# A change to a kernel

A Trainium2 kernel in raw Bass. Each change is traced through the code before it is run; then its result is given, and at the end why.

## The inputs

From the reference program:

~~~python
D_MODEL = 1024
BATCH = 1
SEQ = 512
DEPTH = 2
N_HEADS = 16
HEAD_DIM = 64
A_HEADS = 8
B_HEADS = 8
MOBA_BLOCK = 256
MOBA_TOPK = 3
MOBA_Q_CHUNK = 64
IDX_HEADS = 16
IDX_DIM = 64
DSA_TOPK_MAX = 256
DSA_Q_CHUNK = 128
DILATED_PATTERNS = ((128, 1), (512, 4), (2048, 16))
REL_BUCKETS = 32
REL_MAX_DIST = 128
D_FF = 2816
CONV_WIDTH = 3
RMS_EPS = 1e-6
DEPTH_2 = 1
CTX_LEN = 256
GRID_W = 64
BRANCH_WIDTH = 512
N_BRANCH = 3
A_KV_HEADS = 2
WINDOW = 128
B_KV_HEADS = 2
C_HEADS = 4
C_DK = 128
C_DV = 128
CHUNK = 64
BLOCK = 128
CONV_W = 3
ROPE_THETA = 10000.0
AXIS_ROPE_DIM = HEAD_DIM // 2
N_MOD = 6
EPS = 1e-6
NEG_BIG = -1e30
PROJ_SIZES = (A_HEADS * HEAD_DIM, A_KV_HEADS * HEAD_DIM, A_KV_HEADS * HEAD_DIM,
              B_HEADS * HEAD_DIM, B_KV_HEADS * HEAD_DIM, B_KV_HEADS * HEAD_DIM,
              C_HEADS * C_DK, C_HEADS * C_DK, C_HEADS * C_DK, C_HEADS * C_DV, C_HEADS * C_DV,
              N_BRANCH * D_MODEL)
PROJ_WIDTH = sum(PROJ_SIZES)
def setup_inputs(seed=0):
    out = dict(first_inputs(seed))
    for name, value in second_inputs(seed + 1).items():
        if name != "x":
            out[name + "_2"] = value
    return out
def setup_inputs(seed=0):
    import zlib
    import numpy as np
    out = dict(_drawn_inputs(seed))
    spreads = {}
    factors = {'idx_k_norm': 4.696,
     'attn_norm': 2.96,
     'final_norm': 2.809,
     'ctx_2': 4.4,
     'b_mod_2': 2.826,
     'norm_mix_2': 7.284,
     'norm_ffn_2': 9.971,
     'sink_a_2': 8.0,
     'qn_b_2': 8.0,
     'kn_b_2': 8.0,
     'gn_c_2': 8.0,
     'b_dw_2': 23.633}
    for name, (base, spread) in spreads.items():
        noise = np.random.default_rng([zlib.crc32(name.encode()), seed]).standard_normal(out[name].shape)
        drawn = base * np.exp(spread * noise) if base else spread * noise
        out[name] = jnp.asarray(drawn.astype(out[name].dtype))
    for name, factor in factors.items():
        out[name] = (out[name] * factor).astype(out[name].dtype)
    return out
~~~

## The kernel

This version passes the check below. Parts that the changes do not touch are left out, as marked.

~~~python
import math
from contextlib import ExitStack
import numpy as np
import concourse.bass as bass
from concourse import mybir
F = mybir.dt.float32
R = mybir.dt.float32r
U8 = mybir.dt.uint8
ALU = mybir.AluOpType
ACT = mybir.ActivationFunctionType
AX = mybir.AxisListType
S = 512
# ... lines 13 to 16 left out
CTX = 256
# ... lines 18 to 26 left out
for _name, _n in (("attn0", 8), ("attn1", 8), ("ffn0", 8), ("ffn1", 8), ("final", 8), ("mix2", 8), ("ffn2", 8),
# ... lines 28 to 75 left out
    def up(self, step, by=1):
        self.n += by
        self.value[step] = self.n
        return self.sem, by
    def at(self, step):
        return self.sem, 0 if self.counting else self.value[step]
# ... lines 82 to 89 left out
        self.do, self.seen = do, {}
    def wait_ge(self, sem, value):
        if self.seen.get(id(sem), 0) < value:
            self.do.wait_ge(sem, value)
            self.seen[id(sem)] = value
def build(nc, t, out):
    ctx = ExitStack()
    with ctx:
        build_in(nc, t, out, ctx)
def build_in(nc, t, out, ctx):
    signals = []
    def signal(name):
        signals.append(Signal(ctx.enter_context(nc.semaphore(name))))
        return signals[-1]
    def several(name, n):
        return [signal(f"{name}{i}") for i in range(n)]
    base0 = (nc.sbuf_base + 63) // 64 * 64
    top = [base0]
    def sb(name, shape, dt=F, at=None):
# ... lines 109 to 116 left out
        return nc.alloc_sbuf_tensor_at(name, list(shape), dt, offset=off)
    psum = ctx.enter_context(nc.psum_tensor("psum", [128, 4096], F))
    ps = [psum[:, i * 1024:i * 1024 + 1024] for i in range(4)]
    bank = [psum[:, i * 512:i * 512 + 512] for i in range(8)]
# ... lines 121 to 180 left out
    hcH = sb("hcH", [128, KD, CTX], R)
    hcL = sb("hcL", [128, KD, CTX], R)
    mixed2 = sb("mixed2", [128, 8, S])
    yc_at = top[0]
    yc = sb("yc", [128, 4, S])
    mark3 = top[0]
    zc = [sb(f"zc{i}", [128, 768]) for i in range(2)]
    vc = sb("vc", [128, 768])
    qts = [sb("qt0", [128, S])]
    mark4 = top[0]
    SP = sb("SP", [128, 2, 2, 769])
    PU_at = top[0]
    PU = sb("PU", [128, 12, 128])
    aqT = sb("aqT", [128, 4, S])
    bqT = sb("bqT", [128, 4, S])
    akT, bkT = [sb(f"{x}kT", [128, 768], at=yc_at + 2048 + 3072 * i) for i, x in enumerate("ab")]
# ... lines 197 to 200 left out
    nothing = sb("nothing", [128, 768])
# ... lines 202 to 214 left out
    qts.append(sb("qt1", [128, S]))
    E4 = sb("E4", [128, 4, 4, 128])
    Z = [in_blocks(ssum[:, :]), in_blocks(hf[1][:, :])]
# ... lines 218 to 227 left out
    gt, tmp = sq, hf
    top[0] = mark1
    mH, mL = sb("mH", [128, KD, S], R), sb("mL", [128, KD, S], R)
    def state(d, c):
        n_ = 4 * d + c
        return st8[n_ // 3][:, n_ % 3, :]
    def mask(n_):
        return lmask[n_ // 8][:, n_ % 8:n_ % 8 + 1, :].to_broadcast([128, 4, 128])
    def C(name, a=0, b=None):
        lo, hi = CN[name]
        return cn[:, lo + a:(hi if b is None else lo + b)]
    def M(name, a=0, b=None):
        lo, hi = SM[name]
        return sm[:, lo + a:(hi if b is None else lo + b)]
    ident = C("ident")
    d_x, d_cn, d_sm = several("d_x", 4), signal("d_cn"), signal("d_sm")
    d_raw = several("d_raw", NR)
    d_rel, d_oh, d_mrow, d_toep = signal("d_rel"), signal("d_oh"), signal("d_mrow"), signal("d_toep")
    d_tm, d_mod = several("d_tm", 4), several("d_mod", 4)
    d_ctx, d_rope, d_band, d_dec, d_lm, d_out = (signal(f"d_{x}") for x in ("ctx", "rope", "band", "dec", "lm", "out"))
    w_hi, w_lo, gemm = signal("w_hi"), signal("w_lo"), signal("gemm")
    ev_a, ev_v = signal("ev_a"), signal("ev_v")
    eps_s, x_s, sq_s, ss_v, ss_p, tot = (signal(x) for x in ("eps_s", "x_s", "sq_s", "ss_v", "ss_p", "tot"))
    rs_ln, rs_s, hf_s, hh_s, hs_s, hl_v, hl_p = (
        signal(x) for x in ("rs_ln", "rs_s", "hf_s", "hh_s", "hs_s", "hl_v", "hl_p"))
    tab, tab_v = signal("tab"), signal("tab_v")
    ik_sq, ik_mm, ik_ln, ik_rs, ik_k, ik_t, ik_w = (
# ... lines 255 to 261 stand in the diff
    sg2, sgv = signal("sg2"), signal("sgv")
    d_c, mo_c, mo_v = several("d_c", 2), signal("mo_c"), signal("mo_v")
    bl, rr_mm, rr_v, rr_a = signal("bl"), signal("rr_mm"), signal("rr_v"), signal("rr_a")
    rp_mm, rp_u, rp_c, rp_d = (signal(x) for x in ("rp_mm", "rp_u", "rp_c", "rp_d"))
    hn_s, hn_mm, hn_ln, hn_rs, hn_x = (signal(x) for x in ("hn_s", "hn_mm", "hn_ln", "hn_rs", "hn_x"))
    t6_mm, t6_c = signal("t6_mm"), signal("t6_c")
    g_k, g_fa, g_fv, g_fe, g_lt, g_lh, g_ll = (signal("g_" + x) for x in ("k", "fa", "fv", "fe", "lt", "lh", "ll"))
    g_kt, g_cu, g_e, g_kd, g_dc, g_E, g_kv, g_st = (
        signal("g_" + x) for x in ("kt", "cu", "e", "kd", "dc", "E", "kv", "st"))
    g_zi, g_zm, g_cp, g_qa, g_w1, g_w2, g_pm, g_o = (
        signal("g_" + x) for x in ("zi", "zm", "cp", "qa", "w1", "w2", "pm", "o"))
    g_ty, g_tz = signal("g_ty"), signal("g_tz")
    y_h, y_lv, y_lp, m_g, m_v, m_p, m_h, m_l, fin_s = (
        signal(x) for x in ("y_h", "y_lv", "y_lp", "m_g", "m_v", "m_p", "m_h", "m_l", "fin_s"))
    units = weight_units()
    at = {u: n for n, u in enumerate(units)}
    def size(n):
        name = units[n][0]
        return KTS[name], (16 if name == "wi" else 128)
    def flat_of(buf, n):
        kt, nc_ = size(n)
        return buf[n % 3][:, :kt * nc_]
    def tiles_of(buf, n):
        return flat_of(buf, n).rearrange("p (k c) -> p k c", k=size(n)[0])
    def low_at(n):
        return w_lo.at(n)
    def sp_raw(sp, n):
# ... lines 289 to 292 left out
    def ac_high(ac, n):
        if n < len(units):
            ac.wait_ge(*d_raw[n % NR].at(n))
            if n >= NH:
                ac.wait_ge(*gemm.at(n - NH))
            ac.do.activation(flat_of(wHb, n), flat_of(rawb, n), ACT.Copy).then_inc(*w_hi.up(n))
# ... lines 299 to 303 left out
    def pe_steps(pe, n, parts, group):
        H, L, kt = tiles_of(wHb, n), tiles_of(wLb, n), size(n)[0]
        pe.wait_ge(*low_at(n))
        for k in range(kt):
            for high, low, o, ready in parts:
                ready(k)
                pe.do.matmul(o, H[:, k, :], high(k), start=k == 0, stop=False)
                pe.do.matmul(o, H[:, k, :], low(k), start=False, stop=False)
                ins = pe.do.matmul(o, L[:, k, :], high(k), start=False, stop=k == kt - 1)
            if k == kt - 1:
                ins.then_inc(*gemm.up(n))
            if k % group == group - 1:
                yield
    def pe_unit(pe, n, *parts):
        for _ in pe_steps(pe, n, parts, size(n)[0]):
# ... lines 319 to 325 left out
    def h_part(pe, z, o):
        high, low, ready = norm_ready(pe, z, (hH, hL))
        return high, low, o, ready
    def c_part(pe, o):
        high, low, ready = norm_ready(pe, "ctx", (hcH, hcL))
        return high, low, o, ready
    def ac_square(ac, z, k, x):
        dst = ssum if k == 0 else sq[k % 2]
        if k >= 3:
            ac.wait_ge(*(ss_v if z == "attn0" else ss_p).at((z, k - 2)))
        ac.do.activation(dst[:, :x.shape[1]], x, ACT.Square).then_inc(*sq_s.up((z, k)))
# ... lines 337 to 371 left out
    def ac_norm(ac, z, n, dH, shift=None):
        for k in range(KD):
            h = hf[k % 2][:, :n]
            ac.wait_ge(*hf_s.at((z, k)))
            if shift is None:
                ac.do.activation(dH(k), h, ACT.Copy).then_inc(*hh_s.up((z, k)))
                continue
# ... lines 379 to 417 left out
    def ac_begin(ac):
# ... lines 419 to 421 left out
        for n in range(3):
            ac_high(ac, n)
# ... lines 424 to 443 left out
    class Unit:
        def __init__(self, layer, u, name, index, kind, c, half=0):
            self.layer, self.u, self.n, self.kind, self.c, self.half = layer, u, at[name, index], kind, c, half
            self.name, self.index = name, index
# ... lines 448 to 460 left out
    def evicted(x):
# ... lines 462 to 467 left out
        return ev_a.at(x.n)
    def layer_order(a):
# ... lines 470 to 473 left out
        else:
            out_ = [("ticks", 80)]
            for n in range(24):
                out_ += [("ticks", 1), ("index", n), ("ticks", 1)] + ([("keep", 1)] if n >= 8 else [])
# ... lines 478 to 483 left out
    def follow(a, ticks, steps, index=None, keep=None):
        for what, n in layer_order(a):
# ... lines 486 to 490 left out
            elif what == "index" and index is not None:
                index(n)
# ... lines 493 to 498 left out
    def pe_fill(pe, layer):
        def turn(x):
            pe.wait_ge(*ev_a.at(x.n))
            for i in range(4):
                ins = pe.do.transpose(x.bank[:, i * 128:i * 128 + 128], hf[x.c % 2][:, i * 128:i * 128 + 128], ident)
            ins.then_inc(*vt_mm.up((layer, x.c)))
# ... lines 505 to 508 left out
        for x in fill[layer]:
# ... lines 510 to 516 left out
            else:
                part = h_part(pe, f"attn{layer}", x.bank[0:16, :] if x.kind == "wi" else x.bank)
            before_ = fill[layer][x.u - 1] if x.u else x
            for i, _ in enumerate(pe_steps(pe, x.n, [part], 1)):
# ... lines 521 to 524 left out
                yield
    def ac_fill(ac, layer):
        def turn(x):
# ... lines 528 to 530 left out
            ac.do.activation(vR[:, x.c % 3, :, :], in_blocks(x.bank), ACT.Copy).then_inc(*vt_c.up((layer, x.c)))
        for x in fill[layer]:
            before_ = fill[layer][x.u - 1] if x.u else x
            for i in range(x.ticks):
                if i == 3 and before_.kind == "v":
                    turn(before_)
                if i < x.ticks - 1:
                    yield
            if x.kind == "wi":
                ac.wait_ge(*gemm.at(x.n))
                ac.do.activation(turned(wit[0:16, :]), in_blocks(x.bank[0:16, :]), ACT.Copy,
                                 scale=0.25).then_inc(*ev_a.up(x.n))
            elif x.kind == "qi":
                if x.c % 2:
                    ac.wait_ge(*gemm.at(x.n))
                    ac.do.activation(turned(qi(x.c)), in_blocks(x.bank), ACT.Copy).then_inc(*ev_a.up(x.n))
                elif x.c == 0:
                    ac_index_key(ac)
            elif x.kind == "v":
# ... lines 550 to 552 left out
                ac.do.activation(hf[x.c % 2][:], x.bank, ACT.Copy).then_inc(*ev_a.up(x.n))
            elif x.kind in "qk":
# ... lines 555 to 557 left out
                if x.kind == "q":
                    ac.do.activation(turned(qT[:, x.c % 3, :]), in_blocks(x.bank), ACT.Copy,
                                     scale=-0.125).then_inc(*ev_a.up(x.n))
                else:
                    ac.do.activation(kT[:, x.c % 3, :], x.bank, ACT.Copy).then_inc(*ev_a.up(x.n))
            ac_high(ac, x.n + 3)
# ... lines 564 to 569 left out
            yield
    def ve_fill(ve, layer):
        for x in fill[layer]:
            for i in range(x.ticks):
                if i == x.ticks // 2 and x.u:
                    ve_low(ve, fill[layer][x.u - 1].n + 3)
                if i < x.ticks - 1:
                    yield
# ... lines 578 to 589 left out
            yield
    def sp_fill(sp, layer):
        for x in fill[layer]:
            for i in range(x.ticks):
                if i == x.ticks // 2 and x.u:
                    sp_raw(sp, fill[layer][x.u - 1].n + 6)
                if i < x.ticks - 1:
                    yield
            if x.u == len(fill[layer]) - 1:
                sp_raw(sp, x.n + 6)
            yield
    def qi(c):
        return (qiA, qiB)[c // 4][:, c % 4, :]
    def pe_index_key(pe):
        pe.wait_ge(*ik_sq.at(0))
        pe.do.matmul(bank[6], C("blk"), sq[0][:], start=True, stop=True).then_inc(*ik_mm.up(0))
        pe.wait_ge(*ev_a.at(at["wi", 0]))
        pe.wait_ge(*tab_v.at(1))
        for i in range(4):
            ins = pe.do.transpose(bank[5][:, i * 16:i * 16 + 16], wit[0:16, i * 128:i * 128 + 128],
                                  C("ident", 0, 16)[0:16, :])
        ins.then_inc(*ik_t.up(0))
# ... lines 612 to 629 left out
    def pe_index(pe, n):
        i, c, W = index_item(n)
        pe.wait_ge(*ik_k.at(0))
        pe.wait_ge(*(ev_v, ev_a)[c % 2].at(at["we", 1 + c]))
# ... lines 634 to 639 left out
        for u in range(2):
            r0 = 64 * u
            ins = pe.do.matmul(bank[4 + 2 * (n % 2) + u][:, :W], qi(c)[r0:r0 + 64, i * 128:i * 128 + 128],
                               kiT[r0:r0 + 64, :W], start=True, stop=True)
        ins.then_inc(*sc_mm.up(n))
    def ac_index(ac, n):
        W = index_item(n)[2]
# ... lines 647 to 651 left out
    def ve_index(ve, n):
# ... lines 653 to 655 left out
        for u in range(2):
            h = 2 * c + u
            w_ = wiR[:, i, h:h + 1]
            if h == 0:
                ve.do.tensor_scalar(sco[i][:], rl[:, n % 2, u, :W], w_, None, ALU.mult).then_inc(*sc_acc.up((n, u)))
            else:
                ve.wait_ge(*sc_acc.at((n, 0) if u else (n - 1, 1)))
                ve.do.scalar_tensor_tensor(sco[i][:], rl[:, n % 2, u, :W], w_, sco[i][:], ALU.mult,
                                           ALU.add).then_inc(*sc_acc.up((n, u)))
        if c == 7:
            ve.wait_ge(*sc_acc.at((n, 1)))
            ve.wait_ge(*d_cn.at(0))
            ve.do.tensor_tensor(sco[i][:, W - 128:W], sco[i][:, W - 128:W], C("causal"),
                                ALU.add).then_inc(*tk_s.up((i, "c")))
    def ve_keep(ve):
        for i in range(1, 4):
            ve.wait_ge(*tk_s.at((i, "c")))
            for r_ in range(KEEP // 8):
                if r_:
                    ve.wait_ge(*tk_s.at((i, r_ - 1, "r")))
                ve.do.max(m8[:], sco[i][:]).then_inc(*tk_s.up((i, r_, "m")))
                ve.wait_ge(*tk_s.at((i, r_, "m")))
                ve.do.match_replace(sco[i][:], m8[:], sco[i][:], LOW).then_inc(*tk_s.up((i, r_, "r")))
                yield
            ve.wait_ge(*tk_s.at((i, KEEP // 8 - 1, "r")))
            ve.do.tensor_scalar(sco[i][:], sco[i][:], -2e38, BIG, ALU.is_gt, ALU.mult).then_inc(*tk_s.up(i))
            yield
    wide_n = 32
    def wide_at(s):
        return s // 16, s % 16 // 4, s % 4
    def wide_parts(s, u):
        g, _, i = wide_at(s)
        if g:
            blocks, runs = ([0, 1, 2, 3, 4, 5], [4, 2]) if u == 0 else ([4, 5, 0, 1, 2, 3], [2, 4])
# ... lines 690 to 696 stand in the diff
        every = [(u, k) for u in range(2) for k in range(len(wide_parts(s, u)[0]))]
        return [every[n:n + 4] for n in range(0, len(every), 4)]
    wide_turns = [(s, n) for s in range(wide_n) for n in range(len(wide_groups(s)))]
    def v_rows(g, b):
        return (avR, bvR)[g][b // 3][:, b % 3, :]
    def pe_wide_turn(pe, s, n):
        k = wide_turns.index((s, n))
        if k >= 2:
            pe.wait_ge(*at_c.at(("wide", *wide_turns[k - 2])))
        pe.wait_ge(*at_p.at(("wide", s, 1)))
        for e, (u, x) in enumerate(wide_groups(s)[n]):
            c_ = 1 + 128 * x
            ins = pe.do.transpose(bank[5 + k % 2][:, e * 128:e * 128 + 128], SP[:, s % 2, u, c_:c_ + 128], ident)
        ins.then_inc(*at_t.up(("wide", s, n)))
    def pe_wide(pe):
        for s in range(wide_n + 2):
            if s < wide_n:
                g, c, i = wide_at(s)
                if s:
                    pe.wait_ge(*at_m.at(("wide", s - 1, 1)))
                pe.wait_ge(*rp_d.at(("q", g, c)))
                pe.wait_ge(*rp_d.at(("k", g)))
                if g:
                    pe.wait_ge(*hn_x.at(("kc", 1)))
                else:
                    pe.wait_ge(*ev_a.at((at["win", 4], "ctx")))
                done = [0, 0]
                for r in range(len(wide_parts(s, 0)[2])):
                    for u in range(2):
# ... lines 726 to 738 stand in the diff
                g, c, i = wide_at(q)
                if i == 0 and q:
                    pe.wait_ge(*at_fh.at(("wide", q // 4 - 1)))
                pe.wait_ge(*t6_c.at((g, 0)))
                pe.wait_ge(*t6_c.at((g, 1)))
                pe.wait_ge(*at_c.at(("wide", q, len(wide_groups(q)) - 1)))
                parts = [wide_parts(q, u)[0] for u in range(2)]
                nb = len(parts[0])
                for k in range(nb):
                    for u in range(2):
                        c0 = 64 * u
                        ins = pe.do.matmul(bank[7][c0:c0 + 64, 128 * i:128 * i + 128], v_rows(g, parts[u][k])[:, c0:c0 + 64],
                                           PU[:, u * nb + k, :], start=k == 0, stop=k == nb - 1)
                ins.then_inc(*at_pv.up(("wide", q)))
            if 1 <= s <= wide_n:
                pe_wide_turn(pe, s - 1, 0)
                pe_wide_turn(pe, s - 1, 1)
            yield
            if 1 <= s <= wide_n:
                for n in range(2, len(wide_groups(s - 1))):
                    pe_wide_turn(pe, s - 1, n)
            yield
    def ac_wide_turn(ac, s, n):
        k = wide_turns.index((s, n))
        w_ = len(wide_groups(s)[n])
        ac.wait_ge(*at_t.at(("wide", s, n)))
        if s:
            ac.wait_ge(*at_pv.at(("wide", s - 1)))
        ac.do.activation(PU[:, 4 * n:4 * n + w_, :], bank[5 + k % 2][:, :128 * w_].rearrange("p (e n) -> p e n", n=128),
                         ACT.Copy).then_inc(*at_c.up(("wide", s, n)))
    def ac_wide(ac):
        for s in range(wide_n + 2):
            if s < wide_n:
                g, c, i = wide_at(s)
                lo, hi = g, 1 + wide_width(s)
                for u in range(2):
                    h = 8 * g + 2 * c + u
                    ac.wait_ge(*at_m.at(("wide", s, u)))
                    ac.do.activation(SP[:, s % 2, u, lo:hi], SP[:, s % 2, u, lo:hi], ACT.Exp, scale=-1.0,
                                     bias=mn[:, h:h + 1, i], accum_out=den[:, h:h + 1, i]).then_inc(*at_x.up(("wide", s, u)))
# ... lines 779 to 783 left out
            yield
# ... lines 785 to 787 left out
            if s >= 2 and (s - 2) % 4 == 3:
                q = s - 2
                g, c, _ = wide_at(q)
                ac.wait_ge(*at_pv.at(("wide", q)))
                ac.do.activation(mixed2[:, 4 * g + c, :], bank[7], ACT.Copy).then_inc(*at_fh.up(("wide", q // 4)))
            yield
    def ve_wide(ve):
        for s in range(wide_n + 2):
            if s < wide_n:
                g, c, i = wide_at(s)
                W = wide_width(s)
                ve.wait_ge(*at_s.at(("wide", s)))
                ve.wait_ge(*d_band.at(0))
                if s >= 2:
                    ve.wait_ge(*at_t.at(("wide", s - 2, len(wide_groups(s - 2)) - 1)))
                else:
                    ve.wait_ge(*t6_mm.at(1))
                for u in range(2):
                    h = 8 * g + 2 * c + u
                    sink = sc1[:, 40 + c + 4 * u:41 + c + 4 * u]
                    if g == 0:
                        ve.do.tensor_copy(SP[:, s % 2, u, 0:1], sink).then_inc(*at_i.up(("wide", s, u)))
                    bias = nothing[:, 0:W] if g else band[:, 128:640] if i == 0 else band[:, 0:W]
                    o = wide_parts(s, u)[1]
                    ve.do.tensor_tensor_reduce(SP[:, s % 2, u, 1:1 + W], psum[:, o:o + W], bias, 1.0, BIG if g else sink,
                                               ALU.add, ALU.min, mn[:, h:h + 1, i]).then_inc(*at_m.up(("wide", s, u)))
            yield
            if s < wide_n:
                g, c, i = wide_at(s)
                W = wide_width(s)
                h = 8 * g + 2 * c
                ve.wait_ge(*at_x.at(("wide", s, 0)))
                ve.wait_ge(*at_x.at(("wide", s, 1)))
                dcol = den[:, h:h + 2, i]
                ve.do.reciprocal(dcol, dcol).then_inc(*at_r.up(("wide", s)))
                ve.wait_ge(*at_r.at(("wide", s)))
                for u in range(2):
                    p_ = SP[:, s % 2, u, 1:1 + W]
                    ve.do.tensor_scalar(p_, p_, den[:, h + u:h + u + 1, i], None, ALU.mult).then_inc(*at_p.up(("wide", s, u)))
            yield
# ... lines 828 to 838 left out
    def pe_pairs(pe, a):
        for s in range(35):
            if s < 32:
                p, i = s // 4, s % 4
                W = 128 * (i + 1)
# ... lines 844 to 847 left out
                pe.wait_ge(*ev_a.at(qkv(a.layer, "q", p).n))
                pe.wait_ge(*ev_a.at(qkv(a.layer, "k", p).n))
                for u in range(2):
                    r0 = 64 * u
                    ins = pe.do.matmul(bank[u][:, :W], qT[r0:r0 + 64, p % 3, i * 128:i * 128 + 128],
                                       kT[r0:r0 + 64, p % 3, :W], start=True, stop=True)
                ins.then_inc(*at_s.up((a.key, s)))
            if (p := a.end_of(s - 2)) is not None:
# ... lines 856 to 859 left out
                for b in range(4):
                    for u in range(2):
                        c0 = 64 * u
                        ins = pe.do.matmul(bank[6 + p % 2][c0:c0 + 64, 128 * b:], vR[:, p % 3, b, c0:c0 + 64],
                                           PT[:, u, b, 128 * b:], start=b == 0, stop=b == 3)
                ins.then_inc(*at_pv.up((a.key, p)))
            yield
            if 1 <= s <= 32:
# ... lines 868 to 871 left out
                for u in range(2):
                    for b in range(q % 4 + 1):
                        ins = pe.do.transpose(bank[4 + u][:, b * 128:b * 128 + 128],
                                              Pr[:, q % 2, u, b * 128:b * 128 + 128], ident)
                ins.then_inc(*at_t.up((a.key, q)))
            yield
    def ac_pairs(ac, a):
        for s in range(35):
            if s < 32:
                p, i = s // 4, s % 4
                W = 128 * (i + 1)
# ... lines 883 to 889 left out
            yield
            if (p := a.end_of(s - 2)) is not None:
                ac.wait_ge(*at_pv.at((a.key, p)))
                ac.do.activation(in_blocks(mixH[:, p, :]), turned(bank[6 + p % 2]), ACT.Copy).then_inc(*at_fh.up((a.key, p)))
            if 1 <= s <= 32:
# ... lines 895 to 899 left out
                ac.do.activation(PT[:, :, 0:i + 1, i * 128:i * 128 + 128],
                                 ps[2].rearrange("p (u b n) -> p u b n", u=2, b=4)[:, :, 0:i + 1, :],
                                 ACT.Copy).then_inc(*at_c.up((a.key, q)))
            yield
    def ve_pairs(ve, a, bias):
        for s in range(35):
# ... lines 906 to 909 left out
            if s < 32:
                p, i = s // 4, s % 4
                W = 128 * (i + 1)
# ... lines 913 to 919 left out
            yield
# ... lines 921 to 931 left out
            yield
# ... lines 933 to 949 left out
    def sp_tiles(sp, a):
        for s in range(35):
# ... lines 952 to 956 left out
            yield
            yield
# ... lines 959 to 966 left out
    def po_masked(po, a):
        steps = [s for s in range(32) if is_masked(a, s)]
        for k, s in enumerate(steps):
            i = s % 4
            W = 128 * (i + 1)
# ... lines 972 to 1051 left out
    def pe_ffn(pe, layer):
        up, down, z = f"up{layer}", f"dn{layer}", normed[layer]
# ... lines 1054 to 1058 left out
        for half in range(2):
            for j in range(HALF):
                n = half * HALF + j
                for what, u, b in (("v", n, j % 2), ("g", 22 + n, 2 + j % 2)):
# ... lines 1063 to 1071 left out
                    pe_unit(pe, at[up, u], h_part(pe, z, bank[b]))
# ... lines 1073 to 1084 left out
    def ac_ffn(ac, layer, shift=None):
        up, down, z = f"up{layer}", f"dn{layer}", normed[layer]
# ... lines 1087 to 1092 left out
        for r_ in range((2, 1, 0)[layer]):
            ac.wait_ge(*d_c[r_].at(layer))
            ac.do.activation(cbc[r_][:], cbc[r_][:], ACT.Silu).then_inc(*mo_c.up((layer, r_)))
        j0 = (TAPS2 if layer == 2 else TAPS1)[0][1]
        for half in range(2):
            for j in range(HALF):
                n = half * HALF + j
                q = j % 2
                for what, u, b, dst in (("v", n, q, cv), ("g", 22 + n, 2 + q, cg_)):
                    ac_high(ac, at[up, u] + 3)
# ... lines 1103 to 1109 left out
                    ac.do.activation(dst[q][:], bank[b], ACT.Identity, scale=M(cw, j0 * 44 + u, j0 * 44 + u + 1),
# ... lines 1111 to 1114 left out
                ac.do.activation(sg[q][:], cg_[q][:], ACT.Silu).then_inc(*sg_a.up((layer, n)))
# ... lines 1116 to 1118 left out
                ac.do.activation(gH[:, j, :], sg[q][:], ACT.Copy).then_inc(*gh_s.up((layer, n)))
            for m in range(8):
                ac_high(ac, at[down, half * 8 + m] + 3)
# ... lines 1122 to 1137 left out
    def ve_ffn(ve, layer, gain, shift=None, scale=None):
        up, down, z = f"up{layer}", f"dn{layer}", normed[layer]
# ... lines 1140 to 1151 left out
        for half in range(2):
            for j in range(HALF):
                n = half * HALF + j
                q = j % 2
                for what, u, b, dst in (("v", n, q, cv), ("g", 22 + n, 2 + q, cg_)):
                    ve_low(ve, at[up, u] + 3)
                    d = dst[q]
                    ve.wait_ge(*cv_a.at((layer, n, what)))
                    for i, (off, tap) in enumerate(taps):
                        w_ = M(cw, tap * 44 + u, tap * 44 + u + 1)
# ... lines 1162 to 1164 left out
                        ve.do.scalar_tensor_tensor(to, of, w_, to, ALU.mult, ALU.add).then_inc(
# ... lines 1166 to 1184 left out
        up, down, z = f"up{layer}", f"dn{layer}", normed[layer]
# ... lines 1186 to 1200 left out
        up, down = f"up{layer}", f"dn{layer}"
# ... lines 1202 to 1250 left out
    def job_order():
        out_, jobs = [], []
        def start(job, n):
            for j in list(jobs):
                out_.append(("part", *j[0], j[1]))
                j[1] += 1
                if j[1] == j[2]:
                    jobs.remove(j)
# ... lines 1259 to 1261 left out
        def queries(g):
            for c in range(4):
                out_.append(("unit", "q", g, c))
                start(("q", g, c), 2 + g)
                if g == 0 and c == 1:
                    out_.append(("ctx",))
# ... lines 1268 to 1285 left out
    def rope_of(kind, g, c):
        r = ropes2.index((kind, g, c))
        if kind == "k":
            return r, qtmp[g], (akT, bkT)[g][:, 0:S]
        return r, qtmp[c], (aqT, bqT)[g][:, c, :]
    norms2 = [x for k_, g, c in [(x[1], x[2], x[3]) for x in order2 if x[0] == "part" and x[2] == 1 and x[4] == 1]
              if k_ != "v" for x in ([("kx", 1), ("kc", 1)] if k_ == "k" else [("q", 1, c)])]
    def normed_head(key):
        if key == ("kx", 1):
            return qtmp[1], S, M("kn")
        if key == ("kc", 1):
            return bkT[:, S:], CTX, M("kn")
# ... lines 1298 to 1302 left out
    def pe_block2(pe):
# ... lines 1304 to 1308 left out
        for x in order2:
            if x[0] == "ctx":
                pe.wait_ge(*rs_ln.at("end1"))
                pe_total(pe, "ctx", CTX)
            elif x[0] == "unit":
                _, kind, g, c = x
                n, (b, b1) = unit2(kind, g, c), banks2(kind, c)
                for y in (b, b1):
                    if y in read:
                        pe.wait_ge(*ev_a.at(read[y]))
                if b1 is None:
                    pe_unit(pe, n, h_part(pe, "mix2", bank[b]))
                else:
                    pe_unit(pe, n, h_part(pe, "mix2", bank[b]), c_part(pe, bank[b1][:, :CTX]))
                    read[b1] = (n, "ctx")
                read[b] = n
            elif x[1] == "v" and x[4] == 1:
                g = x[2]
                pe.wait_ge(*ev_a.at((unit2("v", g, 0), "ctx")))
# ... lines 1328 to 1332 left out
            elif is_rope(x[1], x[2], x[4]):
# ... lines 1334 to 1338 left out
                if x[2] == 0:
                    pe.wait_ge(*ev_a.at(unit2(*x[1:4])))
# ... lines 1341 to 1344 left out
            elif x[2] == 1 and x[4] == 1:
                for key in head_keys(x[1], x[3]):
                    i, n_ = norms2.index(key), normed_head(key)[1]
                    pe.wait_ge(*(hn_ln.at(norms2[i - 1]) if i else rs_ln.at("ctx")))
                    pe.wait_ge(*hn_s.at(key))
                    pe.do.matmul(bank[7][:, :n_], C("blk"), sq[0][:, :n_], start=True, stop=True).then_inc(*hn_mm.up(key))
        pe.wait_ge(*ev_a.at(unit2("q", 1, 3)))
# ... lines 1352 to 1354 left out
    def pe_turn6(pe, key, src, b0, b1):
        for c in range(6):
            ins = pe.do.transpose(b128((b0, b1)[c // 3], c % 3), src[:, c * 128:c * 128 + 128], ident)
        ins.then_inc(*t6_mm.up(key))
    def ve_turn6(ve, key, dst, b0, b1):
        ve.wait_ge(*t6_mm.at(key))
        ve.do.tensor_copy(dst[0], b3(bank[b0][:, 0:384], 3)).then_inc(*t6_c.up((key, 0)))
        ve.do.tensor_copy(dst[1], b3(bank[b1][:, 0:384], 3)).then_inc(*t6_c.up((key, 1)))
    def ac_block2(ac):
# ... lines 1364 to 1370 left out
        ac_norm(ac, "mix2", S, tiles(hH), shift_x)
# ... lines 1372 to 1374 left out
        for k in range(KD):
            ac_square(ac, "ctx", k, ctxT[:, k, :])
        for x in order2:
            if x[0] == "ctx":
                ac_scale(ac, "ctx", CTX)
                ac_norm(ac, "ctx", CTX, tiles(hcH), shift_c)
            elif x[0] == "unit":
                ac_high(ac, unit2(*x[1:4]) + 3)
            elif x[4] == 0:
# ... lines 1384 to 1386 left out
                if kind == "v":
                    ac.do.activation(vtmp[g][:, 0:S], bank[b], ACT.Copy).then_inc(*ev_a.up(n))
                    ac.do.activation(vtmp[g][:, S:768], bank[b1][:, :CTX], ACT.Copy).then_inc(*ev_a.up((n, "ctx")))
                    continue
                i = g if kind == "k" else c
                users = [y for y in ropes2 if (y[1] if y[0] == "k" else y[2]) == i]
                if (u := users.index((kind, g, c))):
                    ac.wait_ge(*rp_mm.at(rope_key(*users[u - 1])))
                    ac.wait_ge(*rp_c.at(rope_key(*users[u - 1])))
                ac.do.activation(qtmp[i], bank[b], ACT.Copy,
                                 scale=(-0.125, 1.0)[g] if kind == "q" else 1.0).then_inc(*ev_a.up(n))
                if kind == "k":
                    ac.do.activation((akT, bkT)[g][:, S:], bank[b1][:, :CTX], ACT.Copy).then_inc(*ev_a.up((n, "ctx")))
            elif x[1] != "v" and x[2] == 1 and x[4] == 1:
                for key in head_keys(x[1], x[3]):
                    i = norms2.index(key)
                    src, n_, _ = normed_head(key)
                    ac.wait_ge(*ev_a.at((unit2("k", 1, 0), "ctx") if key == ("kc", 1) else unit2(*x[1:4])))
                    ac.wait_ge(*(hn_mm.at(norms2[i - 1]) if i else tot.at("ctx")))
                    ac.do.activation(sq[0][:, :n_], src, ACT.Square).then_inc(*hn_s.up(key))
                    ac.wait_ge(*hn_mm.at(key))
                    ac.wait_ge(*(hn_x.at(norms2[i - 1]) if i else hf_s.at(("ctx", 7))))
                    ac.do.activation(rs[:, :n_], bank[7][:, :n_], ACT.Ln, scale=1.0 / 64,
                                     bias=eps_t[:, 0:1]).then_inc(*hn_ln.up(key))
                    ac.wait_ge(*hn_ln.at(key))
                    ac.do.activation(rs[:, :n_], rs[:, :n_], ACT.Exp, scale=-0.5).then_inc(*hn_rs.up(key))
        context_read(ac)
    def context_read(lane):
        lane.wait_ge(*hl_v.at(("ctx", 6)))
        lane.wait_ge(*hl_p.at(("ctx", 7)))
        lane.wait_ge(*hh_s.at(("ctx", 7)))
# ... lines 1418 to 1420 left out
    def ve_block2(ve):
        ve.wait_ge(*mod_last(47))
        ve.do.scalar_tensor_tensor(gm, modT[:, 8:16, 0], 1.0, M("mix2"), ALU.add, ALU.mult).then_inc(*bl.up("gm"))
        ve.do.scalar_tensor_tensor(gc, modT[:, 8:16, 1], 1.0, M("mix2"), ALU.add, ALU.mult).then_inc(*bl.up("gc"))
# ... lines 1425 to 1441 left out
        ve_norm(ve, "mix2", S, xt, lambda k: sc1[:, 48 + k:49 + k], rr[:], tiles(hH), tiles(hL),
# ... lines 1443 to 1446 left out
        for x in order2:
            if x[0] == "ctx":
                ve.wait_ge(*rs_s.at("ctx"))
                ve.wait_ge(*rp_d.at(rope_key(*ropes2[0])))
                ve.wait_ge(*hl_p.at(("mix2", 7)))
                ve_norm(ve, "ctx", CTX, lambda k: ctxT[:, k, :], lambda k: gc[:, k:k + 1], rs[:, :CTX], tiles(hcH),
# ... lines 1453 to 1458 left out
            elif is_rope(x[1], x[2], x[4]):
                r = ropes2.index(tuple(x[1:4]))
# ... lines 1461 to 1465 left out
                if r >= 1:
                    ve.wait_ge(*hl_p.at(("ctx", 7)))
                    ve.wait_ge(*hl_v.at(("ctx", 6)))
                ve.do.tensor_tensor(hf[r % 2][:], bank[4 + r % 2], ropes[:, 1, :], ALU.mult).then_inc(*rp_u.up(key))
            elif x[2] == 1 and x[4] == 1:
                for key in head_keys(x[1], x[3]):
                    src, n_, gain = normed_head(key)
                    ve.wait_ge(*hn_rs.at(key))
                    ve.do.scalar_tensor_tensor(src, src, gain, rs[:, :n_], ALU.mult, ALU.mult).then_inc(*hn_x.up(key))
        context_read(ve)
    def po_block2(po):
        ffn1_done(po)
        po.wait_ge(*gemm.at(at["up1", 43]))
        po_norm(po, "mix2", S, tiles(hH), tiles(hL), shift_x)
        for k in range(KD):
            po_squares(po, "ctx", k, CTX)
        for x in order2:
            if x[0] == "ctx":
                po_norm(po, "ctx", CTX, tiles(hcH), tiles(hcL), shift_c)
            elif x[0] == "part" and is_rope(x[1], x[2], x[4]):
                r, src, dst = rope_of(*x[1:4])
                key = rope_key(*x[1:4])
                if x[2] == 0:
                    po.wait_ge(*ev_a.at(unit2(*x[1:4])))
# ... lines 1490 to 1492 left out
                po.do.tensor_tensor(dst, src, ropes[:, 0, :], ALU.mult).then_inc(*rp_c.up(key))
                po.wait_ge(*rp_u.at(key))
                po.wait_ge(*rp_c.at(key))
                po.do.tensor_tensor(dst, dst, hf[r % 2][:], ALU.add).then_inc(*rp_d.up(key))
# ... lines 1497 to 1504 left out
    def g_begin(lane):
        lane.wait_ge(*at_pv.at(("wide", wide_n - 1)))
        lane.wait_ge(*at_fh.at(("wide", wide_n // 4 - 1)))
        lane.wait_ge(*at_p.at(("wide", wide_n - 1, 1)))
    both_d = [(h, d) for h in range(4) for d in range(2)]
    def turn_before(h, d):
        i = both_d.index((h, d))
        return both_d[i - 1] if i else None
    def turn_after(h, d):
        i = both_d.index((h, d))
        return both_d[i + 1] if i < 7 else None
    def g_order():
        out_ = [("ticks", 0, 99), ("fa", 0, 0), ("fb", 0, 0)]
        for h in range(4):
            for d in range(2):
                nxt = turn_after(h, d)
                out_ += [("ticks", h + 1, 4 if d == 0 else 2), ("lf", h, d)]
                out_ += [("v6", h, d)] if d == 0 else []
                out_ += [("tail", h - 1, d)] if d == 0 and h else []
                out_ += [("ticks", h + 1, 2), ("kt", h, d), ("decay", h, d, 0), ("kv", h, d), ("ticks", h + 1, 1),
                         ("state", h, d)]
                out_ += [("zi", h, d)] if d == 1 else []
                out_ += [("qa", h, d), ("make", h, d, 1), ("make", h, d, 2), ("ticks", h + 1, 1), ("use", h, d, 1),
                         ("make", h, d, 3), ("ticks", h + 1, 1), ("use", h, d, 2), ("decay", h, d, 1),
                         ("ticks", h + 1, 2), ("use", h, d, 3), ("make", h, d, 4), ("make", h, d, 5),
                         ("ticks", h + 1, 2)]
                out_ += [("fa", *nxt)] if nxt else []
                out_ += [("use", h, d, 4), ("make", h, d, 6), ("ticks", h + 1, 1), ("use", h, d, 5), ("make", h, d, 7)]
                out_ += [("fb", *nxt)] if nxt else []
                out_ += [("ticks", h + 1, 1), ("use", h, d, 6), ("use", h, d, 7)]
            out_ += [("ticks", h + 1, 99), ("out", h)]
        return out_ + [("tail", 3, 0)]
    order_g = g_order()
    def g_units(h):
        return [(at["win", 16 + h], "f"), (at["win", 24 + h], "v"), (at["win", 12 + h], "q"), (at["win", 20 + h], "b"),
                (at["win", 28 + h], "s")]
    def g_unit_before(n):
        every = [x for h in range(4) for x in g_units(h)]
        i = [x[0] for x in every].index(n)
        return every[i - 1] if i else None
    def g_read(n, what):
        return ev_a.at(n if what in "qs" else (n, "ctx"))
    def pe_heads(pe, h):
        for n, what in g_units(h) if h < 4 else ():
# ... lines 1549 to 1577 stand in the diff
                if k == (3 if what in "qs" else 7):
                    ve_low(ve, n + 3)
                yield
    def ticks(gens, make, lane, h, n):
        if h not in gens:
            gens[h] = make(lane, h)
        for _ in range(n):
            next(gens[h], None)
    def z_done(lane, h, d):
        lane.wait_ge(*ev_a.at((at["win", (16, 20)[d] + h], "ctx")))
    def pe_recurrence(pe, gens):
        g_begin(pe)
        for x in order_g:
            what, h, d = x[0], x[1], x[2] if len(x) > 2 else None
            if what == "ticks":
                ticks(gens, pe_heads, pe, h, d)
            elif what == "lf":
                pe.wait_ge(*g_fv.at((h, d, 0)))
                if (p := turn_before(h, d)):
                    pe.wait_ge(*g_E.at((*p, 1, 1)))
                for c in range(6):
                    ins = pe.do.transpose(b128(4 + c // 4, c % 4), lfc[:, c * 128:c * 128 + 128], ident)
                ins.then_inc(*g_lt.up((h, d)))
            elif what == "v6":
                pe.wait_ge(*ev_a.at((at["win", 24 + h], "ctx")))
                if (p := turn_before(h, d)):
                    pe.wait_ge(*g_E.at((*p, 1, 3)))
                pe_turn6(pe, ("h", h), vc, 6, 7)
# ... lines 1606 to 1609 left out
            elif what == "kt":
# ... lines 1611 to 1615 left out
                for c in range(6):
                    ins = pe.do.transpose(b128(6 + c // 4, c % 4), kcc[d][:, c * 128:c * 128 + 128], ident)
                ins.then_inc(*g_kt.up((h, d)))
# ... lines 1619 to 1622 left out
                pe.do.matmul(bank[5][:, :CTX], uR[:, d, :], lfH[:, 4:6, :], start=True, stop=False)
                pe.do.matmul(bank[5][:, :CTX], uR[:, d, :], lfL[:, 4:6, :], start=False,
# ... lines 1625 to 1638 left out
            elif what == "kv":
# ... lines 1640 to 1646 left out
                for c in range(6):
                    o = b128(2, c) if c < 4 else b128(3, c - 4)
                    ins = pe.do.matmul(o, kd[:, c, :], vr[:, c, :], start=True, stop=True)
                ins.then_inc(*g_kv.up((h, d)))
            elif what == "zi":
                pe.wait_ge(*g_zi.at(h))
                pe.wait_ge(*ev_a.at(at["win", 12 + h]))
                pe.wait_ge(*g_st.at((h, 1, 1)))
                for c in range(4):
                    ins = pe.do.matmul(b128(3, c), Z[0][:, c, :], in_blocks(qts[h % 2][:, :])[:, c, :], start=True, stop=True)
                ins.then_inc(*g_zm.up(h))
            elif what == "use":
# ... lines 1659 to 1668 left out
                for c in range(4):
                    ins = pe.do.matmul(b128(pb, c), Z[z_][:, c, :], Z[z_][:, c, :], start=True, stop=True)
                ins.then_inc(*g_pm.up((h, d, mat)))
            elif what == "out":
                pe.wait_ge(*g_cp.at((h, 1, 7)))
                for c in range(4):
# ... lines 1675 to 1678 left out
                    ins = pe.do.matmul(b128(2, c), state(1, c), qa[1][:, c, :], start=False, stop=True)
                ins.then_inc(*g_o.up(h))
    def ac_recurrence(ac, gens):
        g_begin(ac)
        for x in order_g:
# ... lines 1684 to 1686 left out
            elif what == "fa":
# ... lines 1688 to 1690 left out
                ac.do.activation(t6[:], zc[d][:], ACT.Abs).then_inc(*g_fa.up((h, d, 0)))
# ... lines 1692 to 1695 left out
            elif what == "fb":
                ac.wait_ge(*g_fv.at((h, d, 1)))
# ... lines 1698 to 1702 left out
                ac.wait_ge(*g_fv.at((h, d, 2)))
# ... lines 1704 to 1706 left out
            elif what == "lf":
                ac.wait_ge(*g_lt.at((h, d)))
                ac.do.activation(lfH[:, 0:4, :], b3(bank[4], 4), ACT.Copy).then_inc(*g_lh.up((h, d, 0)))
                ac.do.activation(lfH[:, 4:6, :], b3(bank[5][:, :CTX], 2), ACT.Copy).then_inc(*g_lh.up((h, d, 1)))
# ... lines 1711 to 1719 left out
            elif what == "kt":
# ... lines 1721 to 1723 left out
                ac.do.activation(t6[:, S:768], bank[5][:, :CTX], ACT.Exp).then_inc(*g_e.up((h, d, 1)))
# ... lines 1725 to 1750 left out
    def ve_recurrence(ve, gens):
# ... lines 1752 to 1761 left out
        for x in order_g:
# ... lines 1763 to 1765 left out
            elif what == "fb":
# ... lines 1767 to 1771 left out
                ve.do.scalar_tensor_tensor(lfc[:], zc[d][:], 0.0, t6[:], ALU.min, ALU.subtract).then_inc(*g_fv.up((h, d, 0)))
                ve.wait_ge(*g_fv.at((h, d, 0)))
                ve.do.tensor_tensor(t6[:], lfc[:], zc[d][:], ALU.subtract).then_inc(*g_fv.up((h, d, 1)))
                ve.do.tensor_reduce(f6r[:], lfc[:, :].rearrange("p (c n) -> p c n", n=128), AX.X,
                                    ALU.add).then_inc(*g_fv.up((h, d, 2)))
            elif what == "lf":
# ... lines 1778 to 1781 left out
                ve.do.tensor_tensor(lfL[:, 4:6, :], b3(bank[5][:, :CTX], 2), lfH[:, 4:6, :].bitcast(F),
# ... lines 1783 to 1790 left out
            elif what == "kt":
# ... lines 1792 to 1795 left out
                ve.do.tensor_tensor(kd[:, 4:6, :], b3(bank[7][:, :CTX], 2), in_blocks(t6[:, S:768]),
# ... lines 1797 to 1818 left out
            elif what == "qa":
                ve.wait_ge(*g_E.at((h, d, 0, 3)))
                ve.wait_ge(*ev_a.at(at["win", 12 + h]))
# ... lines 1822 to 1824 left out
                ve.do.tensor_tensor(qa[d], in_blocks(qts[h % 2][:, :]), E4[:, :, 0, :], ALU.mult).then_inc(*g_qa.up((h, d)))
            elif what == "make":
# ... lines 1827 to 1830 left out
                pair_mult(ve, halves(Z[mat % 2], b_), halves(E4[:, :, mat % 4, :], b_),
                          halves(in_blocks(qts[h % 2][:, :]), b_), (1, 0)[d]).then_inc(*g_w1.up((h, d, mat)))
# ... lines 1833 to 1841 left out
    def po_recurrence(po):
        g_begin(po)
        for x in order_g:
            what, h, d = x[0], x[1], x[2] if len(x) > 2 else None
            if what == "tail":
                po.wait_ge(*g_ty.at(h))
                po.wait_ge(*ev_a.at(at["win", 28 + h]))
                po.do.tensor_tensor(yc[:, h, :], yc[:, h, :], rs[:], ALU.mult).then_inc(*g_tz.up(h))
# ... lines 1850 to 1874 left out
    def branch(c):
        return mixed2[:, c, :] if c < 8 else yc[:, c - 8, :]
    merge2 = [(m, br) for m in range(8) for br in range(3)]
    def pe_merge(pe):
        g_end(pe)
        pe.wait_ge(*ev_a.at(at["win", 31]))
        for n, (m, br) in enumerate(merge2):
# ... lines 1882 to 1887 left out
            pe_unit(pe, at["win", 32 + 8 * br + m], h_part(pe, "mix2", bank[z]))
# ... lines 1889 to 1896 left out
    def ac_merge(ac):
        g_end(ac)
        for c in range(12):
            ac.do.activation(yH[:, c, :], branch(c), ACT.Copy).then_inc(*y_h.up(c))
        for n, (m, br) in enumerate(merge2):
            z = n % 2
            ac_high(ac, at["win", 32 + 8 * br + m] + 3)
# ... lines 1904 to 1907 left out
            ac_high(ac, at["wbr", 8 * br + m] + 3)
            if br == 2:
# ... lines 1910 to 1915 left out
                ac.do.activation(mH[:, m, :], acc[m % 2][:], ACT.Copy).then_inc(*m_h.up(m))
        for m in range(8):
            ac_high(ac, at["wout", m] + 3)
# ... lines 1919 to 2059 left out
    blk = ctx.enter_context(nc.Block())
# ... lines 2061 to 2096 left out
        up = tt_ >= mid
# ... lines 2098 to 2134 left out
def lay(i):
# ... lines 2136 to 2146 left out
    put("mix2", cols(g["norm_mix_2"]))
# ... lines 2148 to 2159 left out
    o["ctxT"] = np.ascontiguousarray(g["ctx_2"][0].T.reshape(8, 128, CTX).transpose(1, 0, 2))
# ... lines 2161 to 2182 left out
def kernel(**inputs):
    import concourse.bacc as _bacc
    from concourse.bass_utils import run_bass_kernel_spmd as _run
# ... lines 2186 to 2195 left out
~~~

## The check

Each version is built for the chip and then run in the instruction-level simulator with its race detector on. The run must end, and the outputs must be finite and agree with the reference within bounds. A version can fail by a data race, a semaphore race, a deadlock, NaN or inf, wrong values, a read of memory that it has not written, or a refusal by the build. The simulator fills memory that was never written with NaN and refuses most reads of bytes that still belong to an earlier tile.

## Change 1, to the kernel above

~~~diff
--- before.py
+++ after.py
@@ -255,7 +255,6 @@
         signal(x) for x in ("ik_sq", "ik_mm", "ik_ln", "ik_rs", "ik_k", "ik_t", "ik_w"))
     sc_mm, sc_rl, sc_acc, tk_s = signal("sc_mm"), signal("sc_rl"), signal("sc_acc"), signal("tk_s")
     vt_mm, vt_c = signal("vt_mm"), signal("vt_c")
-    at_b = signal("at_b")
     at_s, at_bz, at_i, at_m, at_x, at_r, at_p, at_t, at_c, at_pv, at_fh, at_low = (
         signal("at_" + x) for x in ("s", "bz", "i", "m", "x", "r", "p", "t", "c", "pv", "fh", "low"))
     cv_a, cv_v, sg_a, sg_p, gh_s, gl_s = (signal(x) for x in ("cv_a", "cv_v", "sg_a", "sg_p", "gh_s", "gl_s"))
@@ -690,7 +689,7 @@
         else:
             blocks = [b for b in (i - 1, i) if b >= 0] + [4, 5] + [b for b in (i + 1,) if b < 4]
             runs = [len(blocks[:blocks.index(4)]), 2] + [1] * (i < 3)
-        return blocks, (1024 if u == 0 else 1920 if g == 0 and i == 0 else 1792), runs
+        return blocks, (1536 if u == 0 else 896 if g == 0 and i == 0 else 768), runs
     def wide_width(s):
         return 128 * len(wide_parts(s, 0)[0])
     def wide_groups(s):
@@ -726,13 +725,9 @@
                         blocks, at0, runs = wide_parts(s, u)
                         w_, b, r0 = 128 * runs[r], blocks[done[u]], 64 * u
                         o = at0 + 128 * done[u]
-                        if u == 0 and o >= 1536:
-                            pe.wait_ge(*at_b.at(("wide", s)))
                         ins = pe.do.matmul(psum[:, o:o + w_], (aqT, bqT)[g][r0:r0 + 64, c, i * 128:i * 128 + 128],
                                            (akT, bkT)[g][r0:r0 + 64, b * 128:b * 128 + w_], start=True, stop=True)
                         done[u] += runs[r]
-                        if u == 1 and r == 0:
-                            ins.then_inc(*at_b.up(("wide", s)))
                 ins.then_inc(*at_s.up(("wide", s)))
             if s >= 2:
                 q = s - 2
@@ -1549,29 +1544,28 @@
             if (p := g_unit_before(n)) is not None:
                 pe.wait_ge(*g_read(*p))
             if what in "qs":
-                yield from pe_steps(pe, n, [h_part(pe, "mix2", bank["qs".index(what)])], 2)
+                yield from pe_steps(pe, n, [h_part(pe, "mix2", bank[0])], 2)
             else:
                 yield from pe_steps(pe, n, [h_part(pe, "mix2", bank[0]), c_part(pe, bank[1][:, :CTX])], 1)
     def ac_heads(ac, h):
         for n, what in g_units(h) if h < 4 else ():
-            for k in range(4 if what in "qs" else 8):
-                if k == (3 if what in "qs" else 7):
-                    ac_high(ac, n + 3)
+            for k in range(3 if what in "qs" else 7):
                 yield
             ac.wait_ge(*gemm.at(n))
             if what in "qs":
                 if what == "q" and h >= 2:
                     ac.wait_ge(*g_o.at(h - 2))
-                ac.do.activation(qts[h % 2][:] if what == "q" else yc[:, h, :], bank["qs".index(what)],
-                                 ACT.Silu).then_inc(*ev_a.up(n))
-                continue
-            if h and what == "v":
-                ac.wait_ge(*t6_mm.at(("h", h - 1)))
-            elif h:
-                ac.wait_ge(*g_fv.at((h - 1, "fb".index(what), 1)))
-            dst = {"f": zc[0], "b": zc[1], "v": vc}[what]
-            ac.do.activation(dst[:, 0:S], bank[0], ACT.Copy).then_inc(*ev_a.up(n))
-            ac.do.activation(dst[:, S:768], bank[1][:, :CTX], ACT.Copy).then_inc(*ev_a.up((n, "ctx")))
+                ac.do.activation(qts[h % 2][:] if what == "q" else yc[:, h, :], bank[0], ACT.Silu).then_inc(*ev_a.up(n))
+            else:
+                if h and what == "v":
+                    ac.wait_ge(*t6_mm.at(("h", h - 1)))
+                elif h:
+                    ac.wait_ge(*g_fv.at((h - 1, "fb".index(what), 1)))
+                dst = {"f": zc[0], "b": zc[1], "v": vc}[what]
+                ac.do.activation(dst[:, 0:S], bank[0], ACT.Copy).then_inc(*ev_a.up(n))
+                ac.do.activation(dst[:, S:768], bank[1][:, :CTX], ACT.Copy).then_inc(*ev_a.up((n, "ctx")))
+            ac_high(ac, n + 3)
+            yield
     def ve_heads(ve, h):
         for n, what in g_units(h) if h < 4 else ():
             for k in range(4 if what in "qs" else 8):
~~~

### Trace

1. The diff, hunk by hunk.
   - Signals: `at_b` is no longer created.
   - `wide_parts`: the score columns move. Head u=0 goes from 1024 to 1536. Head u=1 goes from 1792 (1920 for g=0, i=0) to 768 (896).
   - `pe_wide`: the wait and increment on `at_b` go away.
   - `pe_heads`: units "q" and "s" both go to `bank[0]`; "s" was in `bank[1]`. Units "f", "v" and "b" keep `bank[0]` plus `bank[1][:, :CTX]`.
   - `ac_heads`: eviction comes after 3 or 7 yields, then `ac_high(ac, n + 3)`, then one yield. "s" is read from `bank[0]`.

2. The name `at_b`: both printed uses are the deleted ones, `pe.wait_ge(*at_b.at(...))` and `ins.then_inc(*at_b.up(...))`. `signal("at_" + x)` in the next line makes other names. No printed line still needs it.

3. Does any score run cross a bank boundary?
   - s=0 (g=0, i=0): blocks [0,4,5,1], runs [1,2,1]. u=0 writes 1536–1664, 1664–1920, 1920–2048. u=1 writes 896–1024, 1024–1280, 1280–1408.
   - s=1: runs [2,2,1]. u=0 writes 1536–1792, 1792–2048, 2048–2176. u=1 writes 768–1024, 1024–1280, 1280–1408.
   - s=3: runs [2,2]. u=0 ends at 2048, u=1 at 1280.
   - s=31 (g=1): u=0 with [4,2] writes 1536–2048 and 2048–2304. u=1 with [2,4] writes 768–1024 and 1024–1536.
   
   Every run stays within a 512-column bank. The DVE slice `psum[:, o:o + W]` reads the same `o`, so addresses agree.

4. What did `at_b` guard, and is it still needed? Formerly u=0 at g=1 reached 1536–1792 in bank 3, where u=1 also wrote from 1792. The two heads use rows 0–63 and 64–127, which are different row tiles. The Trainium skill's PSUM page states that different row tiles may not write one bank at once. Now u=0 has banks 3 and 4 and u=1 has banks 1 and 2, so the heads share none. The removed ordering is not missed between the heads.

5. Who else uses banks 1 to 4 in this phase? The transposes use `bank[5 + k % 2]` and the product uses `bank[7]`. Bank 4 ends at 2560, and u=0 ends at 2304. Banks 2, 3 and 4 were used by the old layout for the same scores. Bank 1 is new to the wide phase, and its other user is `pe_heads`, through `c_part(pe, bank[1][:, :CTX])`, columns 512–767.

6. Does `pe_heads` for head 0 run during `pe_wide`? The driver is left out. The printed evidence is this.
   - `pe_recurrence(pe, gens)` receives `gens` from outside, and `ticks` makes a generator only `if h not in gens`.
   - `order_g` begins with `("ticks", 0, 99)`, which drains whatever remains of head 0.
   - `zc`, `vc` and `qts[0]` lie below `mark4`, apart from `SP` and `PU`; `qt1` is allocated later.
   - `akT` is placed at `yc_at + 2048`, leaving exactly `yc[:, 0, :]` free, which is the destination of head 0's "s" unit.
   
   Everything head 0 writes is kept clear of the wide buffers, so head 0 is laid out to advance alongside the wide steps. Moving "s" out of bank 1 in this diff fits the same reading, since a 512-column result there would overwrite scores at 768.

7. Head 0 costs 8 + 8 + 4 + 8 + 4 = 32 ticks on PE. For "f" the call is `pe_steps(..., 1)`, so a yield follows each k of 8. The matmuls for k=0 start the bank-1 group with `start=k == 0`; those for k=1..7 have `start=False`. Between yields the wide steps can issue u=1's run 0, for example 768–1024 at s=2, with `start=True`.

8. Does disjointness of columns 512–767 and 768–1023 suffice for the accumulation? The PSUM page says that a first matmul clears the written bits over the whole 2 KiB bank in the quadrants it writes. The score output covers 128 partitions, so all four quadrants of bank 1 are cleared. The next context matmul, say k=3, finds its bits clear and overwrites columns 512–767. The partial sum of earlier k is lost. The context halves of `zc[0]`, `vc` and `zc[1]` would then hold only a tail of the sum: finite and wrong.

9. Is bank 1 also touched by two engines at once? After `ins.then_inc(*at_s.up(("wide", s)))`, DVE runs `tensor_tensor_reduce(..., psum[:, o:o + W], ...)` with o=768, reading bank 1. PE next waits for these reads only at s+1, by `at_m.at(("wide", s - 1, 1))`. In between it waits on `at_c` and `at_pv`-side items of step s-2 and on `at_p` of step s-1. On DVE's queue `at_p(s-1)` precedes the read of s, so none of these waits covers that read. A head tick at either yield after the scores writes 512–767 of bank 1 while DVE may read bank 1. `pe_steps` waits only on the weights and the normed input, and `pe_heads` waits only on the previous unit's eviction.

10. The ACT side of bank 1: `ac.do.activation(dst[:, S:768], bank[1][:, :CTX], ACT.Copy)` reads bank 1 after `gemm.at(n)`. The PE wait on `g_read(*p)` stands in `pe_heads`, before the next unit. The score matmul of the next wide step has no wait on it. By the same page, two engines in one bank and quadrant at once collide even at disjoint columns. Formerly scores never entered bank 1, so this pair is new.

11. Can the moved eviction deadlock? For "q" ACT now yields 3 times, then waits `gemm.at(n)` in the fourth tick. PE issues k=7, with the increment, in its own fourth tick (group 2, k=6 and 7). For h=1, "f" is evicted at tick 8 and needs `g_fv((0, 0, 1))`, set by `("fb", 0, 0)` at the top of `order_g`. "v" at tick 16 needs `t6_mm(("h", 0))`, issued at `("v6", 0, 0)` after 4 ticks. "b" at tick 28 follows `fb` of (0, 1), which closes the d=0 block after 15 ticks. No cycle shows.

12. Is bank 0 safe for consecutive "b" then "s"? PE waits `g_read` of "b", its context copy, which ACT issues after the bank 0 copy. ScalarE's queue is strict FIFO, and the bank 0 copy's own reading is over before the next copy ends. "v" then "q" has the same form as before. This closes.

13. Weighing: the score layout within itself is sound, and the eviction order holds. The fault is bank 1, shared between head 0's open context accumulation and the u=1 scores. It gives unordered accesses by PE, DVE and ACT to one bank, and it also wipes partial sums. The unordered accesses arise at the first head ticks beside the wide steps and would be met in the run, before outputs are compared. The wiped partial sums alone would give wrong values on a chip. The left-out driver is the main uncertainty. The forecast is a PSUM bank conflict.

Verdict before the run: it fails with a data race (chance of passing: 17 in 100).

### Result

The version failed with a data race.

~~~text
PsumBankConflict: PSUM bank conflict (core 0): DVE READ(psum) and the earlier PE WRITE(psum) both use PSUM bank 1, partitions 0-31, and nothing orders them: the earlier instruction is PE instruction #6096 and engine DVE is only synchronized with PE instructions through #6082.
Prior Instruction I-8003 :  PE Matmult out=[dt.float32@psum_set+512:[[4096, 128], [1, 256]]] in=[dt.float32r@hcH_111_set:[[2048, 128], [1, 256]], dt.float32r@wL0_58_set:[[1408, 128], [1, 128]]] start_tensor_calc=False stop_tensor_calc=False tile_size=(128, 128) tile_position=(0, 0) 
Current Instruction I-15994 : DVE TENSOR_TENSOR_REDUCE_ADD_MIN out=[dt.float32@SP_119_set+2308:[[3076, 128], [1, 640]], dt.float32@mn_71_set+5:[[64, 128], [4, 1]]] in=[dt.float32@psum_set+768:[[4096, 128], [1, 640]], dt.float32@band_130_set:[[640, 128], [1, 640]], dt.float32@sc1_64_set+44:[[64, 128], [1, 1]], 1] isa_opcode=174 verify=True op_name=TENSOR_TENSOR_REDUCE_ADD_MIN rd1_en=True subdim=0 shape=CustomDveShape.TTSS imm2=0.0 row=1 perf_max=0 stateful=False 
~~~

## Trying a fix

Step 9 found it: DVE I-15994 reads `psum` from 768, u=1's scores, while PE I-8003 writes the head's context columns at 512, both in bank 1. The repair must keep head units in `bank[0]` alone: main half, eviction, then context half. Every other bank is taken.

~~~diff
--- before.py
+++ after.py
@@ -301,5 +301,5 @@
             ve.do.tensor_tensor(flat_of(wLb, n), flat_of(rawb, n), flat_of(wHb, n).bitcast(F),
                                 ALU.subtract).then_inc(*w_lo.up(n))
-    def pe_steps(pe, n, parts, group):
+    def pe_steps(pe, n, parts, group, key=None):
         H, L, kt = tiles_of(wHb, n), tiles_of(wLb, n), size(n)[0]
         pe.wait_ge(*low_at(n))
@@ -311,5 +311,5 @@
                 ins = pe.do.matmul(o, L[:, k, :], high(k), start=False, stop=k == kt - 1)
             if k == kt - 1:
-                ins.then_inc(*gemm.up(n))
+                ins.then_inc(*gemm.up(n if key is None else key))
             if k % group == group - 1:
                 yield
@@ -1547,10 +1547,12 @@
                 yield from pe_steps(pe, n, [h_part(pe, "mix2", bank[0])], 2)
             else:
-                yield from pe_steps(pe, n, [h_part(pe, "mix2", bank[0]), c_part(pe, bank[1][:, :CTX])], 1)
+                yield from pe_steps(pe, n, [h_part(pe, "mix2", bank[0])], 2, (n, "main"))
+                pe.wait_ge(*ev_a.at(n))
+                yield from pe_steps(pe, n, [c_part(pe, bank[0][:, :CTX])], 2)
     def ac_heads(ac, h):
         for n, what in g_units(h) if h < 4 else ():
-            for k in range(3 if what in "qs" else 7):
+            for k in range(3):
                 yield
-            ac.wait_ge(*gemm.at(n))
+            ac.wait_ge(*gemm.at(n if what in "qs" else (n, "main")))
             if what in "qs":
                 if what == "q" and h >= 2:
@@ -1564,5 +1566,8 @@
                 dst = {"f": zc[0], "b": zc[1], "v": vc}[what]
                 ac.do.activation(dst[:, 0:S], bank[0], ACT.Copy).then_inc(*ev_a.up(n))
-                ac.do.activation(dst[:, S:768], bank[1][:, :CTX], ACT.Copy).then_inc(*ev_a.up((n, "ctx")))
+                for k in range(4):
+                    yield
+                ac.wait_ge(*gemm.at(n))
+                ac.do.activation(dst[:, S:768], bank[0][:, :CTX], ACT.Copy).then_inc(*ev_a.up((n, "ctx")))
             ac_high(ac, n + 3)
             yield
~~~

Heads no longer touch bank 1, so the scores own banks 1 to 4. PE waits for the main eviction before reusing bank 0, and `gemm.up(n)` still marks the last use of the weights. Both lanes keep 8 ticks per unit. The destination waits come 4 ticks earlier: "v" at tick 12 and "b" at tick 24, still after their producers. The new handshake has the form of the existing one between units. Left-out driver lines remain the main risk. Chance of passing: 84 in 100.

The patched version passed the check.

The run confirms that confining head units to `bank[0]` removes the conflict and that the added handshake ends; the patched version was not run on a chip. It cures the fault. It gives up the context half's independence from the main eviction. "Both lanes keep 8 ticks per unit" holds for "f", "v" and "b"; "q" and "s" keep 4. "Must" was too strict: the transposes in `bank[5 + k % 2]`, put on bank 5 alone with their `at_c` wait moved from turn k-2 to turn k-1, would free bank 6 for head 0's context half. That version was not run.

## Why change 1 failed

The deciding rule, in the message and in the Trainium skill's PSUM page, is bank by quadrant, not bytes: disjoint columns of one bank still collide. The page gives an error and corrupted reads when the two accesses overlap in time, so a run on a chip could go wrong too. Before the change the scores began at column 1024, in banks 2 to 4, so head units and scores shared no bank.

The trace in hindsight. Step 9 decided it, and the message settles step 6's inference from buffer layout and `gens`, made with the driver left out: head 0 does run beside the wide steps.

One step is false. Step 11 has `fb` of (0, 1) closing "the d=0 block after 15 ticks"; the ticks before it are 4+2+1+1+1+2+2+1 = 14, with one more after it. The conclusion there stands, since "b" is evicted at tick 28. In the patched version its first eviction is at tick 24, still later than 14.

Step 9's list of waits is also incomplete: where step s-1 has three groups, `pe_wide_turn(pe, s - 1, 2)` waits on `at_c` of turn 0 of step s-1, and whether that covers DVE's read at the second yield depends on ACT lines left out. The first yield comes before that turn, and at s=1 step 0 has only two groups, so the reported pair is untouched.

Step 8's wiped partial sums and step 10's ACT pair were not shown by a run. The patched version has neither, as its head units never enter bank 1.

To carry over. When a change moves PSUM columns in one phase, list every interleaved generator's banks too, and check each sharing pair of engines by whole bank and quadrant, even when the columns are disjoint.
